# A change to a kernel

A Trainium2 kernel in raw Bass. Each change is traced through the code before it is run; then its result is given, and at the end why.

## The inputs

From the reference program:

~~~python
D_MODEL = 2048
BATCH = 1
SEQ = 256
DEPTH = 2
CHUNK = 64
N_MIXERS = 2
HEAD_DIM = 64
N_HEADS = D_MODEL // HEAD_DIM
N_KV_HEADS = N_HEADS // 8
GROUP = N_HEADS // N_KV_HEADS
WINDOW = 128
WINDOW_CHUNKS = WINDOW // CHUNK
QKV_DIM = (N_HEADS + 2 * N_KV_HEADS) * HEAD_DIM
ROPE_THETA = 10000.0
LRU_WIDTH = D_MODEL
GATE_BLOCKS = 8
GATE_BLOCK_W = LRU_WIDTH // GATE_BLOCKS
CONV_WIDTH = 4
LRU_C = 8.0
D_FF = 4 * D_MODEL
NORM_EPS = 1e-6
NEG_INF = -1e30
kernel_name = "hybrid_swa_sink_rglru_sqrelu_trunk"
_drawn_inputs = setup_inputs
def setup_inputs(seed: int = 0) -> dict:
    key = jax.random.key(seed)
    ks = iter(jax.random.split(key, 32))
    n_a = (DEPTH + N_MIXERS - 1) // N_MIXERS
    n_b = DEPTH // N_MIXERS
    f32 = jnp.float32
    def nrm(shape, fan_in):
        return jax.random.normal(next(ks), shape, f32) * (fan_in ** -0.5)
    def small(shape, s=0.01):
        return jax.random.normal(next(ks), shape, f32) * s
    x = jax.random.normal(next(ks), (BATCH, SEQ, D_MODEL), f32)
    mix_norm = 1.0 + small((DEPTH, D_MODEL), 0.05)
    mlp_norm = 1.0 + small((DEPTH, D_MODEL), 0.05)
    final_norm = 1.0 + small((D_MODEL,), 0.05)
    a_w_qkv = nrm((n_a, D_MODEL, QKV_DIM), D_MODEL)
    a_b_qkv = small((n_a, QKV_DIM))
    a_sinks = jax.random.normal(next(ks), (n_a, N_HEADS), f32) * 0.5
    a_w_o = nrm((n_a, N_HEADS * HEAD_DIM, D_MODEL), N_HEADS * HEAD_DIM)
    a_b_o = small((n_a, D_MODEL))
    b_w_in = nrm((n_b, D_MODEL, 2 * LRU_WIDTH), D_MODEL)
    b_b_in = small((n_b, 2 * LRU_WIDTH))
    b_conv_w = nrm((n_b, CONV_WIDTH, LRU_WIDTH), CONV_WIDTH)
    b_conv_b = small((n_b, LRU_WIDTH))
    b_gate_a_w = nrm((n_b, GATE_BLOCKS, GATE_BLOCK_W, GATE_BLOCK_W), GATE_BLOCK_W)
    b_gate_a_b = small((n_b, LRU_WIDTH))
    b_gate_x_w = nrm((n_b, GATE_BLOCKS, GATE_BLOCK_W, GATE_BLOCK_W), GATE_BLOCK_W)
    b_gate_x_b = small((n_b, LRU_WIDTH))
    u = jax.random.uniform(next(ks), (n_b, LRU_WIDTH), f32, 0.9, 0.999)
    base = u ** (1.0 / LRU_C)
    b_lambda = jnp.log(base) - jnp.log1p(-base)
    b_w_out = nrm((n_b, LRU_WIDTH, D_MODEL), LRU_WIDTH)
    b_b_out = small((n_b, D_MODEL))
    mlp_w_up = nrm((DEPTH, D_MODEL, D_FF), D_MODEL)
    mlp_w_down = nrm((DEPTH, D_FF, D_MODEL), D_FF)
    return {"x": x, "mix_norm": mix_norm, "mlp_norm": mlp_norm, "final_norm": final_norm,
            "a_w_qkv": a_w_qkv, "a_b_qkv": a_b_qkv, "a_sinks": a_sinks, "a_w_o": a_w_o, "a_b_o": a_b_o,
            "b_w_in": b_w_in, "b_b_in": b_b_in, "b_conv_w": b_conv_w, "b_conv_b": b_conv_b,
            "b_gate_a_w": b_gate_a_w, "b_gate_a_b": b_gate_a_b, "b_gate_x_w": b_gate_x_w,
            "b_gate_x_b": b_gate_x_b, "b_lambda": b_lambda, "b_w_out": b_w_out, "b_b_out": b_b_out,
            "mlp_w_up": mlp_w_up, "mlp_w_down": mlp_w_down}
def setup_inputs(seed=0):
    import zlib
    import numpy as np
    out = dict(_drawn_inputs(seed))
    spreads = {}
    factors = {'a_b_qkv': 3.539,
     'a_sinks': 8.0,
     'a_b_o': 3.611,
     'b_b_in': 3.978,
     'b_conv_b': 3.937,
     'b_gate_a_b': 64.0,
     'b_gate_x_b': 29.208,
     'b_b_out': 8.0}
    for name, (base, spread) in spreads.items():
        noise = np.random.default_rng([zlib.crc32(name.encode()), seed]).standard_normal(out[name].shape)
        drawn = base * np.exp(spread * noise) if base else spread * noise
        out[name] = __import__('jax').numpy.asarray(drawn.astype(out[name].dtype))
    for name, factor in factors.items():
        out[name] = (out[name] * factor).astype(out[name].dtype)
    return out
~~~

## The kernel

This version passes the check below. Parts that the changes do not touch are left out, as marked.

~~~python
from contextlib import ExitStack, contextmanager
import numpy as np
import concourse.bass as bass
from concourse import mybir
F32 = mybir.dt.float32
F32R = mybir.dt.float32r
ALU = mybir.AluOpType
ACT = mybir.ActivationFunctionType
AX_X = mybir.AxisListType.X
PART = 128
TOK = 256
D = 2048
KT = D // PART
HEADS = 32
KV_HEADS = 4
HD = 64
D_FF = 4 * D
GROUPS = D_FF // D
GATE_BLOCKS = 8
TAPS = 4
EPS = 1e-6
NEG_BIG = -1e30 * 8.0
SCALE = HD ** -0.5
CH_KT = 4
PAIR_N = 256
CHUNKS = KT // CH_KT
SLOTS = 2 * CHUNKS
Q_QKV = (HEADS + 2 * KV_HEADS) * HD // 512
Q_WO = D // 512
Q_MLP = GROUPS * 2 * (D // 512)
Q_IN = 2 * D // 512
QB_QKV = 0
QB_WO = QB_QKV + Q_QKV
QB_MLP0 = QB_WO + Q_WO
QB_IN = QB_MLP0 + Q_MLP
QB_OUT = QB_IN + Q_IN
QB_MLP1 = QB_OUT + Q_WO
QUADS = QB_MLP1 + Q_MLP
PAIRS = D // PAIR_N
MID_ATT = 0
MID_MLP0 = MID_ATT + PAIRS
MID_LRU = MID_MLP0 + GROUPS * PAIRS
MID_MLP1 = MID_LRU + PAIRS
VEC = {}
# ... lines 45 to 50 left out
VEC_N = _at
def late_done(q):
    return q * SLOTS + 7
class Count:
    def __init__(self, sem):
        self.sem, self.fixed, self.moving = sem, 0, None
    def up(self, instruction):
        instruction.then_inc(self.sem, 1)
        self.fixed += 1
    @property
    def value(self):
        return self.fixed if self.moving is None else self.moving + self.fixed
@contextmanager
def repeat(eng, start, stop, count=None, per_turn=0):
    if count is None:
        with eng.Fori(start, stop) as i:
            yield i
        return
    fixed, moving = count.fixed, count.moving
    with eng.Fori(start, stop) as i:
        turn = (i - start) * per_turn if start else i * per_turn
        count.moving = turn if moving is None else moving + turn
        yield i
        assert count.fixed - fixed == per_turn, (count.fixed - fixed, per_turn)
    count.moving = moving
    count.fixed = fixed + (stop - start) * per_turn
def build(nc, x_l, vec_d, const_d, w_qkv, w_o, w_in, ga_w, gx_w, w_out, w_up, w_down, out_l):
# ... lines 78 to 87 left out
    with ctx:
        def sb(name, shape, dt=F32, at=ctx):
            return at.enter_context(nc.sbuf_tensor(name, shape, dt))
        def sem(name):
            return ctx.enter_context(nc.semaphore(name))
# ... lines 93 to 112 left out
        kpad = sb("kpad", [PART, 2, KV_HEADS, 2, 320], F32R, att)
        vcur = sb("vcur", [PART, 2, 4, 192], F32R, att)
        vraw = sb("vraw", [PART, KV_HEADS, 4, HD], F32, att)
        qz = sb("qz", [PART, 2, 4, 192], F32R, att)
        pt = sb("pt", [PART, 2, 2, 512], F32R, att)
        att.close()
        gate_hi = sb("gate_hi", [PART, 4, PAIR_N], F32R)
        gate_lo = sb("gate_lo", [PART, 4, PAIR_N], F32R)
        xc_split = sb("xc_split", [PART, 2, 2, TOK], F32R)
        gate_raw = sb("gate_raw", [PART, 4, PAIR_N])
        y = sb("y", [PART, 2, TOK])
        ys = sb("ys", [PART, 2, TOK])
        gelu = sb("gelu", [PART, 2, TOK])
        xb = sb("xb", [PART, 2, TOK + TAPS - 1])
        xc = sb("xc", [PART, 2, TOK])
        g_r = sb("g_r", [PART, 2, TOK])
        root_t = sb("root_t", [PART, 2, TOK])
        g_i = sb("g_i", [PART, 2, TOK])
        a_exp = sb("a_exp", [PART, 2, TOK])
        th = sb("th", [PART, 2, TOK])
        decay = sb("decay", [PART, 2, TOK])
        lru = sb("lru", [PART, 12, KT])
        hf = h[:, :, :].rearrange("p k t -> p (k t)")
        prob = hf[:, 0:1024]
        vt = hf[:, 1040:1680].rearrange("p (b t) -> p b t", b=2)
        qa = hf[:, 1680:2192].rearrange("p (b t) -> p b t", b=2)
        qb = hf[:, 2192:2704].rearrange("p (b t) -> p b t", b=2)
        kswap = hf[:, 2704:3216].rearrange("p (b t) -> p b t", b=2)
        stat = hf[:, 3216:3280]
        s_max, s_neg, s_sink, s_esink, s_sum, s_den, s_rden = (stat[:, 8 * i:8 * i + 8] for i in range(7))
        neg_sinks = hf[:, 3280:3344]
        ps = ctx.enter_context(nc.psum_tensor("ps", [PART, 4, 512], F32))
        aux = ctx.enter_context(nc.psum_tensor("aux", [PART, 4, 512], F32))
# ... lines 146 to 156 left out
        dve_step, act_step = sem("dve_step"), sem("act_step")
# ... lines 158 to 160 left out
        rope_in, rotated, rot_read, roped = sem("rope_in"), sem("rotated"), sem("rot_read"), sem("roped")
        kswapped, k_hi, k_ready = sem("kswapped"), sem("k_hi"), sem("k_ready")
        vt_ready, v_transposed, v_read = sem("vt_ready"), sem("v_transposed"), sem("v_read")
        vcur_hi, vcur_ready = sem("vcur_hi"), sem("vcur_ready")
        q_hi, q_ready, scored = sem("q_hi"), sem("q_ready"), sem("scored")
        max_ready, exp_done, probs_ready = sem("max_ready"), sem("exp_done"), sem("probs_ready")
        transposed, pt_hi, pt_ready = sem("transposed"), sem("pt_hi"), sem("pt_ready")
        att_done, att_out_hi = sem("att_done"), sem("att_out_hi")
        gate_loaded, gate_hi_ready, gate_ready = sem("gate_loaded"), sem("gate_hi_ready"), sem("gate_ready")
        gates_done, y_scaled, gelu_ready = sem("gates_done"), sem("y_scaled"), sem("gelu_ready")
        sig_done, decay_in, root_done = sem("sig_done"), sem("decay_in"), sem("root_done")
        y_ready, y_sq, z_ready, y_tanh = sem("y_ready"), sem("y_sq"), sem("z_ready"), sem("y_tanh")
        x_scaled, xb_ready, tap_ready, gated = sem("x_scaled"), sem("xb_ready"), sem("tap_ready"), sem("gated")
        xc_ready, xc_hi, xc_lo = sem("xc_ready"), sem("xc_hi"), sem("xc_lo")
        scanned, lru_out, lru_hi = sem("scanned"), sem("lru_out"), sem("lru_hi")
        lam_abs, lam_exp = sem("lam_abs"), sem("lam_exp")
        hg_ready, final_ready, stored = sem("hg_ready"), sem("final_ready"), sem("stored")
        def col(name, i):
            return vec[:, bass.ds(VEC[name] + i, 1)]
        def bc2(ap):
            return ap.unsqueeze(1).to_broadcast([PART, 2, TOK])
        def h_pair(j):
            return h[:, bass.ds(j * 2, 2), :]
        block = ctx.enter_context(nc.Block())
        @block.sync
        def _(sp):
            def load(q, half_i, s, view, row_tile, column):
                if not (isinstance(q, int) and q == 0):
                    sp.wait_ge(lo_ready, (q - 1) * SLOTS + half_i * CHUNKS + s + 1)
                slot = half_i * CHUNKS + s
                sp.dma_start(w_raw[:, slot, :, :],
                             view[:, bass.ds(row_tile + s * CH_KT, CH_KT), bass.ds(column, PAIR_N)]
                             ).then_inc(raw_loaded[slot], 16)
            def load_quad(q, view, row_tile, column, column_b=None):
                for s in range(CHUNKS):
                    load(q, 0, s, view, row_tile, column)
                for s in range(CHUNKS):
                    load(q, 1, s, view, row_tile, column + PAIR_N if column_b is None else column_b)
            sp.dma_start(vec[:, :], vec_d).then_inc(vec_loaded, 16)
            for s in range(CHUNKS):
# ... lines 201 to 209 left out
            def load_mlp(base, layer):
                with sp.Fori(0, GROUPS) as g:
                    with sp.Fori(0, 4) as i:
                        load_quad(g * 8 + i + base, up_v[layer], 0, g * D + i * 512)
                    with sp.Fori(0, 4) as i:
                        load_quad(g * 8 + i + (base + 4), down_v[layer], g * KT, i * 512)
            load_mlp(QB_MLP0, 0)
            def load_lru(n):
                load_quad(n + QB_IN, in_v, 0, n * PAIR_N, n * PAIR_N + D)
                if not isinstance(n, int):
                    sp.wait_ge(gate_ready, n)
                sp.dma_start(gate_raw[:, 0:2, :], ga_v[:, bass.ds(n * 2, 2), :]).then_inc(gate_loaded, 16)
                sp.dma_start(gate_raw[:, 2:4, :], gx_v[:, bass.ds(n * 2, 2), :]).then_inc(gate_loaded, 16)
            load_lru(0)
            with sp.Fori(1, GATE_BLOCKS) as n:
                load_lru(n)
            with sp.Fori(0, Q_WO) as i:
# ... lines 227 to 233 left out
        def _(pool):
            nc.gpsimd.memset(ones[:, :], 1.0).then_inc(consts_set, 1)
            nc.gpsimd.memset(eps[:, :], EPS).then_inc(consts_set, 1)
            for buf in (kpad[:, 0], kpad[:, 1]):
                nc.gpsimd.memset(buf.bitcast(F32), 0.0).then_inc(zeros_set, 1)
            nc.gpsimd.memset(vcur[:, :, :, :].bitcast(F32), 0.0).then_inc(zeros_set, 1)
            nc.gpsimd.memset(qz[:, :, :, :].bitcast(F32), 0.0).then_inc(zeros_set, 1)
            pool.wait_ge(mid_ready, MID_MLP0)
            pool.dma_start(h[:, :, :], x_l[:, :, :]).then_inc(x_again, 16)
        @block.scalar
        def _(act):
            step = Count(act_step)
            def split_hi(q, half_i, s, used=None):
                slot = half_i * CHUNKS + s
                act.wait_ge(raw_loaded[slot], (q + 1) * 16)
                if used is not None:
                    act.wait_ge(wts_used, used)
                elif not (isinstance(q, int) and q == 0 and half_i == 0):
                    act.wait_ge(wts_used, (q * 2 + half_i - 1) * CHUNKS + s + 1)
                nc.scalar.activation(w_hi[:, s, :, :], w_raw[:, slot, :, :], ACT.Copy).then_inc(hi_ready, 1)
            def next_hi(q, half_i, s):
                split_hi(q, 1, s) if half_i == 0 else split_hi(q + 1, 0, s)
            def copy_half(q, half_i, bias=None, done=None):
                act.wait_ge(wts_used, (q * 2 + half_i + 1) * CHUNKS if done is None else done)
                if not (isinstance(q, int) and q == 0 and half_i == 0):
                    act.wait_ge(psum_free, q * 2 + half_i)
                src = ps[:, 2 * half_i:2 * half_i + 2, TOK:2 * TOK]
                if bias is None:
                    nc.scalar.activation(half[:, :, :], src, ACT.Copy).then_inc(half_copied, 1)
                    return
                name, j = bias
                nc.scalar.activation(half[:, 0, :], src[:, 0, :], ACT.Identity, bias=col(name, j * 2))
                nc.scalar.activation(half[:, 1, :], src[:, 1, :], ACT.Identity,
                                     bias=col(name, j * 2 + 1)).then_inc(half_copied, 1)
            def late_hi(q):
                split_hi(q, 1, 3, late_done(q))
            def norm_operand(j, ready, gain):
                act.wait_ge(h_ready, ready)
                act.wait_ge(acc_ready, ready)
                nc.scalar.activation(sq[:, :, :], h_pair(j), ACT.Square).then_inc(sq_ready, 1)
                for b in range(2):
                    last = nc.scalar.activation(xn[:, 0, bass.ds(j * 2 + b, 1), :], h[:, bass.ds(j * 2 + b, 1), :],
                                                ACT.Copy, scale=col(gain, j * 2 + b))
                last.then_inc(xn_hi, 1)
            def root(n):
                act.wait_ge(stats_done, n + 1)
                nc.scalar.activation(rms[:, :], x3[:, 0:TOK], ACT.Sqrt, bias=eps[:, :], scale=1.0 / D
                                     ).then_inc(rms_ready, 1)
            def residual(q, half_i, j, bias=None, norm=None, done=None):
                copy_half(q, half_i, bias, done)
                if norm is not None:
                    n, gain = norm
                    norm_operand(j, j + (8 * (n - 1) + 1), gain)
# ... lines 287 to 298 left out
            def roped_hi(j):
                act.wait_ge(roped, j + 2)
                nc.scalar.activation(qz[:, 0, :, :].rearrange("p b (c t) -> p b c t", c=3)[:, :, 0:3:2, :],
                                     qa[:, :, :].rearrange("p b (t c x) -> p (b t) c x", t=2, c=2),
                                     ACT.Copy).then_inc(q_hi, 1)
            def pt_split_hi(j):
                act.wait_ge(transposed, j + 1)
                nc.scalar.activation(pt[:, 0, :, :], xs, ACT.Copy).then_inc(pt_hi, 1)
            def softmax_exp(j, b):
                act.wait_ge(max_ready, j + 1)
                if b == 0:
                    nc.scalar.activation(s_esink, s_sink, ACT.Exp)
                for m in range(4 * b, 4 * b + 4):
                    last = nc.scalar.activation(prob[:, m * PART:(m + 1) * PART],
                                                xs[:, b, (m % 4) * PART:(m % 4 + 1) * PART], ACT.Exp,
                                                bias=s_neg[:, m:m + 1], scale=SCALE, accum_out=s_sum[:, m:m + 1])
                last.then_inc(exp_done, 1)
            def att_hi(j):
                act.wait_ge(att_done, j + 1)
                nc.scalar.activation(mid[:, 0, bass.ds(j * 2, 2), :], x0.rearrange("p (b t) -> p b t", b=2),
                                     ACT.Copy).then_inc(att_out_hi, 1)
            def vcur_split_hi(g):
                nc.scalar.activation(vcur[:, 0, :, HD:2 * HD], vraw[:, g, :, :], ACT.Copy).then_inc(vcur_hi, 1)
# ... lines 322 to 353 left out
            def attention_stages(q, half_i, j):
                next_hi(q, half_i, 0)
                if half_i == 0:
                    act.wait_ge(v_read, 1)
                    vcur_split_hi(q - 2)
                next_hi(q, half_i, 1)
                pt_split_hi(j - 1)
                roped_hi(j)
                next_hi(q, half_i, 2)
                att_hi(j - 1)
                softmax_exp(j, 0)
            def attention_step(q, half_i, j):
                attention_stages(q, half_i, j)
                copy_half(q, half_i)
                softmax_exp(j, 1)
                next_hi(q, half_i, 3)
# ... lines 370 to 378 left out
            def residual_step(q, half_i, j, bias=None, norm=None):
                for s in range(3):
                    next_hi(q, half_i, s)
                residual(q, half_i, j, bias, norm)
                next_hi(q, half_i, 3)
# ... lines 384 to 387 left out
            def up_step(q, half_i, j, relus, norm=None):
                for s in range(3):
                    next_hi(q, half_i, s)
                if norm is not None:
                    root(norm)
                copy_half(q, half_i)
                act.wait_ge(relu_ready, relus + 1)
                nc.scalar.activation(mid[:, 0, bass.ds(j * 2, 2), :], u[:, :, :], ACT.Square).then_inc(mid_hi, 1)
                next_hi(q, half_i, 3)
            def mlp(base, norm, gain, relus):
                def up_quad(q, i, r, norm=None):
                    up_step(q, 0, i * 2, r, norm)
                    up_step(q, 1, i * 2 + 1, r + 1)
# ... lines 401 to 420 left out
            def gate_sigmoids(n):
                act.wait_ge(gates_done, n + 1)
                for b in range(2):
                    nc.scalar.activation(g_r[:, b, :], aux[:, 0, b * TOK:(b + 1) * TOK], ACT.Sigmoid,
                                         bias=col("ga_b", n * 2 + b))
                for b in range(2):
                    last = nc.scalar.activation(g_i[:, b, :], aux[:, 1, b * TOK:(b + 1) * TOK], ACT.Sigmoid,
                                                bias=col("gx_b", n * 2 + b))
                last.then_inc(sig_done, 1)
            def decay_tanh(n):
                act.wait_ge(sig_done, n + 1)
                for b in range(2):
                    nc.scalar.activation(th[:, b, :], g_r[:, b, :], ACT.Tanh,
                                         scale=lru[:, 1, bass.ds(n * 2 + b, 1)])
            def decay_exp(n):
                for b in range(2):
                    last = nc.scalar.activation(a_exp[:, b, :], g_r[:, b, :], ACT.Exp,
                                                scale=lru[:, 0, bass.ds(n * 2 + b, 1)])
                last.then_inc(decay_in, 1)
            def y_bias_and_square(n):
                act.wait_ge(y_scaled, n + 1)
                if not (isinstance(n, int) and n == 0):
                    act.wait_ge(gelu_ready, n)
                for b in range(2):
                    last = nc.scalar.activation(y[:, b, :], u[:, b, :], ACT.Identity, bias=col("b_in", n * 2 + b))
                last.then_inc(y_ready, 1)
                act.wait_ge(y_ready, n + 1)
                nc.scalar.activation(ys[:, :, :], y[:, :, :], ACT.Square, scale=0.044715 ** 0.5).then_inc(y_sq, 1)
            def y_tanh_step(n):
                act.wait_ge(z_ready, n + 1)
                nc.scalar.activation(ys[:, :, :], ys[:, :, :], ACT.Tanh, scale=0.7978845608028654).then_inc(y_tanh, 1)
            def roots(n):
                act.wait_ge(decay_in, n + 1)
                nc.scalar.activation(root_t[:, :, :], th[:, :, :], ACT.Sqrt).then_inc(root_done, 1)
            def lru_split_hi(n):
                act.wait_ge(lru_out, n + 1)
                nc.scalar.activation(mid[:, 0, bass.ds(n * 2, 2), :], v[:, :, :], ACT.Copy).then_inc(lru_hi, 1)
            def gate_split_hi(n):
                act.wait_ge(gate_loaded, (n + 1) * 32)
                if not (isinstance(n, int) and n == 0):
                    act.wait_ge(gates_done, n)
                nc.scalar.activation(gate_hi[:, :, :], gate_raw[:, :, :], ACT.Copy).then_inc(gate_hi_ready, 1)
            def conv_first_tap(n):
                act.wait_ge(x_scaled, n + 1)
                for b in range(2):
                    last = nc.scalar.activation(xb[:, b, TAPS - 1:], u[:, b, :], ACT.Identity,
                                                bias=col("b_in", n * 2 + (KT + b)))
                last.then_inc(xb_ready, 1)
                act.wait_ge(xb_ready, n + 1)
                for b in range(2):
                    last = nc.scalar.activation(xc[:, b, :], xb[:, b, 0:TOK], ACT.Identity,
                                                bias=col("conv_b", n * 2 + b), scale=col("conv_w", n * 2 + b))
                last.then_inc(tap_ready, 1)
            def xc_split_hi(n):
                act.wait_ge(xc_ready, n + 1)
                nc.scalar.activation(xc_split[:, 0, :, :], xc[:, :, :], ACT.Copy).then_inc(xc_hi, 1)
            def lru_quad(q, n, before, recur):
                if before:
                    conv_first_tap(n - 1)
                next_hi(q, 0, 0)
                if recur:
                    roots(n - 2)
                if isinstance(n, int) and n == 0:
                    act.wait_ge(lam_abs, 1)
                    nc.scalar.activation(lru[:, 3, :], lru[:, 2, :], ACT.Exp, scale=-1.0).then_inc(lam_exp, 1)
                    root(2)
                next_hi(q, 0, 1)
                if before:
                    xc_split_hi(n - 1)
                next_hi(q, 0, 2)
                copy_half(q, 0)
                next_hi(q, 0, 3)
                if recur:
                    lru_split_hi(n - 2)
                y_bias_and_square(n)
                next_hi(q, 1, 0)
                if before:
                    gate_sigmoids(n - 1)
                gate_split_hi(n)
                if before:
                    decay_tanh(n - 1)
                y_tanh_step(n)
                next_hi(q, 1, 1)
                if before:
                    decay_exp(n - 1)
                next_hi(q, 1, 2)
                copy_half(q, 1)
                next_hi(q, 1, 3)
            lru_quad(QB_IN, 0, False, False)
            lru_quad(QB_IN + 1, 1, True, False)
            with act.Fori(2, GATE_BLOCKS) as n:
                lru_quad(n + QB_IN, n, True, True)
            q, n = QB_OUT, GATE_BLOCKS - 1
            conv_first_tap(n)
            next_hi(q, 0, 0)
            xc_split_hi(n)
            roots(n - 1)
            next_hi(q, 0, 1)
            lru_split_hi(n - 1)
            next_hi(q, 0, 2)
            gate_sigmoids(n)
            decay_tanh(n)
            decay_exp(n)
            roots(n)
            lru_split_hi(n)
            late_hi(q)
            residual(q, 0, 0, ("b_out", 0), (3, "mlp1"), late_done(q))
# ... lines 528 to 531 left out
            last = mlp(QB_MLP1, 3, "mlp1", GROUPS * PAIRS)
            def final_step(q, half_i, j, more=True):
                if more:
                    for s in range(3):
# ... lines 536 to 551 left out
            nc.scalar.activation(rms[:, 0:1], eps[:, :], ACT.Sqrt)
            final_step(last + 3, 1, 7, False)
            root(4)
        @block.vector
        def _(dve):
            step = Count(dve_step)
            def then(ins):
                step.up(ins)
                dve.wait_ge(dve_step, step.value)
            def split_lo(q, half_i, s):
                slot = half_i * CHUNKS + s
                dve.wait_ge(hi_ready, (q * 2 + half_i) * CHUNKS + s + 1)
                nc.vector.tensor_tensor(w_lo[:, s, :, :], w_raw[:, slot, :, :], w_hi[:, s, :, :].bitcast(F32),
                                        ALU.subtract).then_inc(lo_ready, 1)
            def next_lo(q, half_i, s):
                split_lo(q, 1, s) if half_i == 0 else split_lo(q + 1, 0, s)
            def add_halves(q, half_i):
                dve.wait_ge(half_copied, q * 2 + half_i + 1)
                nc.vector.tensor_tensor(u[:, :, :], ps[:, 2 * half_i:2 * half_i + 2, 0:TOK], half[:, :, :],
                                        ALU.add).then_inc(psum_free, 1)
                dve.wait_ge(psum_free, q * 2 + half_i + 1)
            def sum_squares():
                return nc.vector.tensor_tensor(acc[:, :, :], acc[:, :, :], sq[:, :, :], ALU.add)
            def inverse_root(n):
                dve.wait_ge(rms_ready, n + 1)
                then(nc.vector.reciprocal(rstd[:, :], rms[:, :]))
                then(nc.vector.memset(acc[:, :, :], 0.0))
            def norm_operand(j, ready, gain):
                dve.wait_ge(xn_hi, ready + 8)
                for b in range(2):
                    last = nc.vector.scalar_tensor_tensor(
                        xn[:, 1, bass.ds(j * 2 + b, 1), :], in0=h[:, bass.ds(j * 2 + b, 1), :],
                        scalar=col(gain, j * 2 + b), in1=xn[:, 0, bass.ds(j * 2 + b, 1), :].bitcast(F32),
                        op0=ALU.mult, op1=ALU.subtract)
                last.then_inc(xn_ready, 1)
                dve.wait_ge(sq_ready, ready + 8)
                sum_squares().then_inc(acc_ready, 1)
            def residual(q, half_i, j, norm=None):
                add_halves(q, half_i)
                add = nc.vector.tensor_tensor(h_pair(j), h_pair(j), u[:, :, :], ALU.add)
                if norm is not None:
                    n, gain = norm
                    add.then_inc(h_ready, 1)
                    norm_operand(j, j + (8 * (n - 1) + 1), gain)
            def residual_step(q, half_i, j, norm=None):
                for s in range(3):
                    next_lo(q, half_i, s)
                residual(q, half_i, j, norm)
                next_lo(q, half_i, 3)
# ... lines 601 to 617 left out
            def scale_and_bias(q, half_i, tile, out_a, out_b):
                add_halves(q, half_i)
                then(nc.vector.tensor_tensor(u[:, :, :], u[:, :, :], bc2(rstd[:, :]), ALU.mult))
                nc.vector.tensor_scalar(out_a, u[:, 0, :], col(tile[0], tile[1]), None, ALU.add)
                return nc.vector.tensor_scalar(out_b, u[:, 1, :], col(tile[0], tile[1] + 1), None, ALU.add)
            def rope_input(q, half_i, j):
                scale_and_bias(q, half_i, ("b_qkv", j * 2), u[:, 0, :], u[:, 1, :]).then_inc(rope_in, 1)
            def rope(n):
                dve.wait_ge(rotated, n + 1)
                nc.vector.tensor_tensor(qb, x3.rearrange("p (b t) -> p b t", b=2), bc2(sin), ALU.mult
                                        ).then_inc(rot_read, 1)
                then(nc.vector.tensor_tensor(qa, u[:, :, :], bc2(cos), ALU.mult))
                nc.vector.tensor_tensor(qa, qa, qb, ALU.add).then_inc(roped, 1)
            def q_split_lo(j):
                dve.wait_ge(q_hi, j + 1)
                qc = qz[:, :, :, :].rearrange("p h b (c t) -> p h b c t", c=3)
                nc.vector.tensor_tensor(qc[:, 1, :, 0:3:2, :],
                                        qa[:, :, :].rearrange("p b (t c x) -> p (b t) c x", t=2, c=2),
                                        qc[:, 0, :, 0:3:2, :].bitcast(F32), ALU.subtract).then_inc(q_ready, 1)
            def softmax_max(j):
                dve.wait_ge(scored, j + 1)
                first = xs.rearrange("p b (t a c x) -> p b t a c x", t=2, a=2, c=2)
                then(nc.vector.memset(first[0:HD, :, 0, :, 0, :], NEG_BIG))
                then(nc.vector.reduce_max(s_max, xs.rearrange("p b (m k) -> p (b m) k", k=PART), AX_X))
                then(nc.vector.scalar_tensor_tensor(s_neg, in0=s_max, scalar=-SCALE,
                                                    in1=neg_sinks[:, bass.ds(j * 8, 8)], op0=ALU.mult, op1=ALU.min))
                nc.vector.tensor_tensor(s_sink, vec[:, bass.ds(VEC["sinks"] + j * 8, 8)], s_neg, ALU.add
                                        ).then_inc(max_ready, 1)
            def softmax_scale(j):
                dve.wait_ge(exp_done, j * 2 + 2)
                p8 = prob.rearrange("p (m k) -> p m k", k=PART)
                then(nc.vector.tensor_tensor(s_den, s_sum, s_esink, ALU.add))
                then(nc.vector.reciprocal(s_rden, s_den))
                nc.vector.tensor_tensor(p8, p8, s_rden.unsqueeze(2).to_broadcast([PART, 8, PART]), ALU.mult
                                        ).then_inc(probs_ready, 1)
            def pt_split_lo(j):
                dve.wait_ge(pt_hi, j + 1)
                nc.vector.tensor_tensor(pt[:, 1, :, :], xs, pt[:, 0, :, :].bitcast(F32), ALU.subtract
                                        ).then_inc(pt_ready, 1)
            def att_lo(j):
                dve.wait_ge(att_out_hi, j + 1)
                nc.vector.tensor_tensor(mid[:, 1, bass.ds(j * 2, 2), :], x0.rearrange("p (b t) -> p b t", b=2),
                                        mid[:, 0, bass.ds(j * 2, 2), :].bitcast(F32), ALU.subtract
                                        ).then_inc(mid_ready, 1)
            def vcur_split_lo(g):
                dve.wait_ge(vcur_hi, g + 1)
                nc.vector.tensor_tensor(vcur[:, 1, :, HD:2 * HD], vraw[:, g, :, :],
                                        vcur[:, 0, :, HD:2 * HD].bitcast(F32), ALU.subtract
                                        ).then_inc(vcur_ready, 1)
# ... lines 667 to 706 left out
            def attention_stages(q, half_i, j):
                next_lo(q, half_i, 0)
                if half_i == 0:
                    vcur_split_lo(q - 2)
                next_lo(q, half_i, 1)
                pt_split_lo(j - 1)
                rope(j + 1)
                q_split_lo(j)
                next_lo(q, half_i, 2)
                att_lo(j - 1)
                softmax_max(j)
            def attention_step(q, half_i, j):
                attention_stages(q, half_i, j)
                rope_input(q, half_i, j + 1)
                softmax_scale(j)
                next_lo(q, half_i, 3)
# ... lines 723 to 736 left out
            def up_step(q, half_i, j, relus, norm=None):
                for s in range(3):
                    next_lo(q, half_i, s)
                if norm is not None:
                    inverse_root(norm)
                add_halves(q, half_i)
# ... lines 743 to 753 left out
                def up_quad(q, i, r, norm=None):
                    up_step(q, 0, i * 2, r, norm)
                    up_step(q, 1, i * 2 + 1, r + 1)
# ... lines 757 to 776 left out
            def softplus_of_minus_lambda():
                lam = vec[:, VEC["lam"]:VEC["lam"] + KT]
                r = [lru[:, i, :] for i in range(12)]
                then(nc.vector.tensor_scalar(r[4], lam, -1.0, None, ALU.mult))
                nc.vector.tensor_tensor(r[2], lam, r[4], ALU.max).then_inc(lam_abs, 1)
                dve.wait_ge(lam_exp, 1)
                then(nc.vector.tensor_scalar(r[5], r[3], 2.0, None, ALU.add))
                then(nc.vector.reciprocal(r[6], r[5]))
                then(nc.vector.tensor_tensor(r[7], r[3], r[6], ALU.mult))
                then(nc.vector.tensor_tensor(r[8], r[7], r[7], ALU.mult))
                then(nc.vector.tensor_scalar(r[9], r[8], 1.0 / 17, None, ALU.mult))
                for k in (15, 13, 11, 9, 7, 5, 3):
                    then(nc.vector.scalar_tensor_tensor(r[9], in0=r[9], scalar=1.0 / k, in1=r[8],
                                                        op0=ALU.add, op1=ALU.mult))
                then(nc.vector.scalar_tensor_tensor(r[10], in0=r[9], scalar=1.0, in1=r[7],
                                                    op0=ALU.add, op1=ALU.mult))
                then(nc.vector.tensor_scalar(r[11], r[4], 0.0, 0.5, ALU.max, ALU.mult))
                then(nc.vector.tensor_tensor(r[11], r[11], r[10], ALU.add))
                nc.vector.tensor_scalar(lru[:, 0, :], r[11], -16.0, None, ALU.mult)
                then(nc.vector.tensor_scalar(lru[:, 1, :], r[11], 8.0, None, ALU.mult))
            def gate_input(n):
                dve.wait_ge(sig_done, n + 1)
                nc.vector.tensor_tensor(g_i[:, :, :], g_i[:, :, :], xc[:, :, :], ALU.mult).then_inc(gated, 1)
            def decay_terms(n):
                dve.wait_ge(decay_in, n + 1)
                then(nc.vector.scalar_tensor_tensor(decay[:, :, :], in0=a_exp[:, :, :], scalar=1.0,
                                                    in1=th[:, :, :], op0=ALU.add, op1=ALU.mult))
                then(nc.vector.tensor_scalar(decay[:, :, :], decay[:, :, :], -1.0, 1.0, ALU.mult, ALU.add))
            def recurrence(n):
                dve.wait_ge(root_done, n + 1)
                then(nc.vector.scalar_tensor_tensor(a_exp[:, :, :], in0=a_exp[:, :, :], scalar=1.0,
                                                    in1=root_t[:, :, :], op0=ALU.add, op1=ALU.mult))
                then(nc.vector.tensor_tensor(g_i[:, :, :], g_i[:, :, :], a_exp[:, :, :], ALU.mult))
                for b in range(2):
                    ins = nc.vector.tensor_tensor_scan(v[:, b, :], decay[:, b, :], g_i[:, b, :], 0.0,
                                                       ALU.mult, ALU.add)
                ins.then_inc(scanned, 1)
            def recurrent_output(n):
                dve.wait_ge(scanned, n + 1)
                nc.vector.scalar_tensor_tensor(v[:, :, :], in0=v[:, :, :], scalar=0.5, in1=gelu[:, :, :],
                                               op0=ALU.mult, op1=ALU.mult).then_inc(lru_out, 1)
            def gelu_argument(n):
                dve.wait_ge(y_sq, n + 1)
                nc.vector.scalar_tensor_tensor(ys[:, :, :], in0=ys[:, :, :], scalar=1.0, in1=y[:, :, :],
                                               op0=ALU.add, op1=ALU.mult).then_inc(z_ready, 1)
            def gelu_product(n, outs):
                dve.wait_ge(y_tanh, n + 1)
                if outs is not None:
                    dve.wait_ge(lru_out, outs)
                nc.vector.scalar_tensor_tensor(gelu[:, :, :], in0=ys[:, :, :], scalar=1.0, in1=y[:, :, :],
                                               op0=ALU.add, op1=ALU.mult).then_inc(gelu_ready, 1)
            def lru_split_lo(n):
                dve.wait_ge(lru_hi, n + 1)
                nc.vector.tensor_tensor(mid[:, 1, bass.ds(n * 2, 2), :], v[:, :, :],
                                        mid[:, 0, bass.ds(n * 2, 2), :].bitcast(F32), ALU.subtract
                                        ).then_inc(mid_ready, 1)
            def gate_split_lo(n):
                dve.wait_ge(gate_hi_ready, n + 1)
                nc.vector.tensor_tensor(gate_lo[:, :, :], gate_raw[:, :, :], gate_hi[:, :, :].bitcast(F32),
                                        ALU.subtract).then_inc(gate_ready, 1)
            def scaled(q, half_i):
                add_halves(q, half_i)
                return nc.vector.tensor_tensor(u[:, :, :], u[:, :, :], bc2(rstd[:, :]), ALU.mult)
            def conv(n):
                dve.wait_ge(tap_ready, n + 1)
                for tap in range(1, TAPS):
                    for b in range(2):
                        last = nc.vector.scalar_tensor_tensor(
                            xc[:, b, :], in0=xb[:, b, tap:tap + TOK], scalar=col("conv_w", n * 2 + (b + tap * KT)),
                            in1=xc[:, b, :], op0=ALU.mult, op1=ALU.add)
                    if tap < TAPS - 1:
                        then(last)
                last.then_inc(xc_ready, 1)
            def xc_split_lo(n):
                dve.wait_ge(xc_hi, n + 1)
                nc.vector.tensor_tensor(xc_split[:, 1, :, :], xc[:, :, :], xc_split[:, 0, :, :].bitcast(F32),
                                        ALU.subtract).then_inc(xc_lo, 1)
            def lru_quad(q, n, before, recur):
                next_lo(q, 0, 0)
                if before:
                    conv(n - 1)
                if isinstance(n, int) and n == 0:
                    softplus_of_minus_lambda()
                    then(nc.vector.memset(xb[:, :, 0:TAPS - 1], 0.0))
                    inverse_root(2)
                next_lo(q, 0, 1)
                if before:
                    xc_split_lo(n - 1)
                if recur:
                    recurrence(n - 2)
                next_lo(q, 0, 2)
                if recur:
                    recurrent_output(n - 2)
                if before:
                    gelu_product(n - 1, n - 1 if recur else None)
                scaled(q, 0).then_inc(y_scaled, 1)
                next_lo(q, 0, 3)
                if recur:
                    lru_split_lo(n - 2)
                gelu_argument(n)
                next_lo(q, 1, 0)
                gate_split_lo(n)
                if before:
                    gate_input(n - 1)
                next_lo(q, 1, 1)
                next_lo(q, 1, 2)
                scaled(q, 1).then_inc(x_scaled, 1)
                next_lo(q, 1, 3)
                if before:
                    decay_terms(n - 1)
            lru_quad(QB_IN, 0, False, False)
            lru_quad(QB_IN + 1, 1, True, False)
            with repeat(dve, 2, GATE_BLOCKS, step, 6) as n:
                lru_quad(n + QB_IN, n, True, True)
            q, n = QB_OUT, GATE_BLOCKS - 1
            next_lo(q, 0, 0)
            conv(n)
            xc_split_lo(n)
            recurrence(n - 1)
            recurrent_output(n - 1)
            gelu_product(n, n)
            next_lo(q, 0, 1)
            lru_split_lo(n - 1)
            next_lo(q, 0, 2)
            gate_input(n)
            decay_terms(n)
            recurrence(n)
            recurrent_output(n)
            lru_split_lo(n)
            next_lo(q, 0, 3)
            residual(q, 0, 0, (3, "mlp1"))
            residual_step(q, 1, 1, (3, "mlp1"))
            with dve.Fori(1, Q_WO) as i:
                residual_step(i + QB_OUT, 0, i * 2, (3, "mlp1"))
                residual_step(i + QB_OUT, 1, i * 2 + 1, (3, "mlp1"))
            last = mlp(QB_MLP1, 3, "mlp1", GROUPS * PAIRS)
            def final_step(q, half_i, j, more=True):
                if more:
                    for s in range(3):
                        next_lo(q, half_i, s)
                add_halves(q, half_i)
                nc.vector.tensor_tensor(h_pair(j), h_pair(j), u[:, :, :], ALU.add).then_inc(h_ready, 1)
                dve.wait_ge(sq_ready, j + 33)
                sum_squares().then_inc(acc_ready, 1)
                if more:
                    next_lo(q, half_i, 3)
# ... lines 923 to 925 left out
            final_step(last + 3, 0, 6)
            final_step(last + 3, 1, 7, False)
            inverse_root(4)
            dve.wait_ge(hg_ready, PAIRS)
# ... lines 930 to 934 left out
        def _(pe):
            def products(q, half_i, s, operand, ready_sem, ready):
                pe.wait_ge(lo_ready, (q * 2 + half_i) * CHUNKS + s + 1)
                if s == 0 and not (isinstance(q, int) and q == 0):
                    pe.wait_ge(psum_free, q * 2 + half_i - 1)
                pe.wait_ge(ready_sem, ready + 2 * s + 2)
                for b in range(2):
                    bank = ps[:, 2 * half_i + b, :]
                    for k in range(CH_KT):
                        kt = s * CH_KT + k
                        cols = slice(b * PART, b * PART + PART)
                        nc.tensor.matmul(bank[:, :], w_hi[:, s, k, cols], operand[:, :, kt, :],
                                         start=kt == 0, stop=False)
                        last = nc.tensor.matmul(bank[:, TOK:2 * TOK], w_lo[:, s, k, cols], operand[:, 0, kt, :],
                                                start=False, stop=kt == KT - 1)
                last.then_inc(wts_used, 1)
            def pair(q, half_i, operand, ready_sem, ready, between=None):
                for s in range(CHUNKS):
                    products(q, half_i, s, operand, ready_sem, ready)
                    if between and s in between:
                        between[s]()
            def quad(q, operand, ready_sem, ready, between=None, between_b=None):
                pair(q, 0, operand, ready_sem, ready, between)
                pair(q, 1, operand, ready_sem, ready, between_b)
            def three(out, hi_w, lo_w, hi_x, lo_x, first, last):
                nc.tensor.matmul(out, hi_w, hi_x, start=first, stop=False)
                nc.tensor.matmul(out, hi_w, lo_x, start=False, stop=False)
                return nc.tensor.matmul(out, lo_w, hi_x, start=False, stop=last)
            def stats(n):
                pe.wait_ge(acc_ready, 8 * (n + 1))
                nc.tensor.matmul(x3[:, 0:TOK], ones[:, :], acc[:, 0, :], start=True, stop=False)
                nc.tensor.matmul(x3[:, 0:TOK], ones[:, :], acc[:, 1, :], start=False, stop=True
                                 ).then_inc(stats_done, 1)
            def rotate(n):
                pe.wait_ge(rope_in, n + 1)
                nc.tensor.matmul(x3, swap, u[:, :, :], start=True, stop=True).then_inc(rotated, 1)
            def transpose_v():
                pe.wait_ge(vt_ready, 1)
                for b in range(2):
                    for c in range(4):
                        last = nc.tensor.transpose(xs[:, b, c * PART:(c + 1) * PART], vt[:, b, HD * c:HD * c + PART],
                                                   ident)
                last.then_inc(v_transposed, 1)
# ... lines 978 to 994 left out
            def transpose_probs(j):
                pe.wait_ge(probs_ready, j + 1)
                for b in range(2):
                    for t in range(2):
                        for a in range(2):
                            m = 4 * b + 2 * t + a
                            at = a * TOK + t * PART
                            last = nc.tensor.transpose(xs[:, b, at:at + PART], prob[:, m * PART:(m + 1) * PART], ident)
                last.then_inc(transposed, 1)
# ... lines 1004 to 1022 left out
            def after1(j, with_before):
                if with_before:
                    transpose_probs(j - 1)
                rotate(j + 1)
            def after2(j, g, g_before):
                if g_before is not None:
                    attend(j - 1, g_before)
                scores(j, g)
            def attention_pair(q, half_i, j, g, g_before):
                pair(q, half_i, *qkv, {1: lambda: after1(j, g_before is not None), 2: lambda: after2(j, g, g_before)})
# ... lines 1033 to 1036 left out
            def late_quad(q, operand, between):
                for half_i, s in ((0, 0), (0, 1), (0, 2), (1, 0), (1, 1), (1, 2), (0, 3), (1, 3)):
                    products(q, half_i, s, *operand)
                    if (half_i, s) in between:
                        between[half_i, s]()
            def last_heads():
                transpose_probs(PAIRS - 1)
                attend(PAIRS - 1, KV_HEADS - 1)
# ... lines 1045 to 1086 left out
def _rope_tables():
    half = HD // 2
    freqs = (np.float32(10000.0) ** (-np.arange(half, dtype=np.float32) / np.float32(half))).astype(np.float32)
    ang = np.arange(TOK, dtype=np.float32)[:, None] * freqs[None, :]
    p = np.arange(PART)
    cos = np.cos(ang).astype(np.float32).T[p % half]
    sin = np.sin(ang).astype(np.float32).T[p % half] * np.where(p % HD < half, -1.0, 1.0)[:, None]
    swap = np.zeros((PART, PART), np.float32)
    swap[p, p ^ half] = 1.0
    return np.concatenate([cos, sin, swap, np.eye(PART)], axis=1).astype(np.float32)
def _columns(a):
    return np.asarray(a).reshape(-1, PART).T
def kernel(**inputs):
# ... lines 1100 to 1114 left out
    args = [nc.dram_tensor(n, v.shape, mybir.dt.from_np(v.dtype), kind="ExternalInput").ap()
            for n, v in arrays.items()]
    out = nc.dram_tensor("out_l", (PART, KT, TOK), F32, kind="ExternalOutput").ap()
# ... lines 1118 to 1122 left out
~~~

## The check

Each version is built for the chip and then run in the instruction-level simulator with its race detector on. The run must end, and the outputs must be finite and agree with the reference within bounds. A version can fail by a data race, a semaphore race, a deadlock, NaN or inf, wrong values, a read of memory that it has not written, or a refusal by the build. The simulator fills memory that was never written with NaN and refuses most reads of bytes that still belong to an earlier tile.

## Change 1, to the kernel above

~~~diff
--- before.py
+++ after.py
@@ -122,7 +122,7 @@
         gate_raw = sb("gate_raw", [PART, 4, PAIR_N])
         y = sb("y", [PART, 2, TOK])
         ys = sb("ys", [PART, 2, TOK])
-        gelu = sb("gelu", [PART, 2, TOK])
+        gelu = sb("gelu", [PART, 2, 2, TOK])
         xb = sb("xb", [PART, 2, TOK + TAPS - 1])
         xc = sb("xc", [PART, 2, TOK])
         g_r = sb("g_r", [PART, 2, TOK])
@@ -490,16 +490,16 @@
                 next_hi(q, 0, 2)
                 copy_half(q, 0)
                 next_hi(q, 0, 3)
-                if recur:
-                    lru_split_hi(n - 2)
                 y_bias_and_square(n)
                 next_hi(q, 1, 0)
+                y_tanh_step(n)
                 if before:
                     gate_sigmoids(n - 1)
                 gate_split_hi(n)
                 if before:
                     decay_tanh(n - 1)
-                y_tanh_step(n)
+                if recur:
+                    lru_split_hi(n - 2)
                 next_hi(q, 1, 1)
                 if before:
                     decay_exp(n - 1)
@@ -811,19 +811,19 @@
                     ins = nc.vector.tensor_tensor_scan(v[:, b, :], decay[:, b, :], g_i[:, b, :], 0.0,
                                                        ALU.mult, ALU.add)
                 ins.then_inc(scanned, 1)
-            def recurrent_output(n):
+            def recurrent_output(n, parity):
                 dve.wait_ge(scanned, n + 1)
-                nc.vector.scalar_tensor_tensor(v[:, :, :], in0=v[:, :, :], scalar=0.5, in1=gelu[:, :, :],
+                nc.vector.scalar_tensor_tensor(v[:, :, :], in0=v[:, :, :], scalar=0.5, in1=gelu[:, parity, :, :],
                                                op0=ALU.mult, op1=ALU.mult).then_inc(lru_out, 1)
             def gelu_argument(n):
                 dve.wait_ge(y_sq, n + 1)
                 nc.vector.scalar_tensor_tensor(ys[:, :, :], in0=ys[:, :, :], scalar=1.0, in1=y[:, :, :],
                                                op0=ALU.add, op1=ALU.mult).then_inc(z_ready, 1)
-            def gelu_product(n, outs):
+            def gelu_product(n, parity, reused):
                 dve.wait_ge(y_tanh, n + 1)
-                if outs is not None:
-                    dve.wait_ge(lru_out, outs)
-                nc.vector.scalar_tensor_tensor(gelu[:, :, :], in0=ys[:, :, :], scalar=1.0, in1=y[:, :, :],
+                if reused:
+                    dve.wait_ge(lru_out, n - 1)
+                nc.vector.scalar_tensor_tensor(gelu[:, parity, :, :], in0=ys[:, :, :], scalar=1.0, in1=y[:, :, :],
                                                op0=ALU.add, op1=ALU.mult).then_inc(gelu_ready, 1)
             def lru_split_lo(n):
                 dve.wait_ge(lru_hi, n + 1)
@@ -851,57 +851,56 @@
                 dve.wait_ge(xc_hi, n + 1)
                 nc.vector.tensor_tensor(xc_split[:, 1, :, :], xc[:, :, :], xc_split[:, 0, :, :].bitcast(F32),
                                         ALU.subtract).then_inc(xc_lo, 1)
-            def lru_quad(q, n, before, recur):
-                next_lo(q, 0, 0)
+            def lru_quad(q, n, parity, before, recur):
                 if before:
                     conv(n - 1)
+                next_lo(q, 0, 0)
                 if isinstance(n, int) and n == 0:
                     softplus_of_minus_lambda()
                     then(nc.vector.memset(xb[:, :, 0:TAPS - 1], 0.0))
                     inverse_root(2)
-                next_lo(q, 0, 1)
                 if before:
                     xc_split_lo(n - 1)
+                next_lo(q, 0, 1)
+                next_lo(q, 0, 2)
+                scaled(q, 0).then_inc(y_scaled, 1)
+                next_lo(q, 0, 3)
+                gelu_argument(n)
+                next_lo(q, 1, 0)
                 if recur:
                     recurrence(n - 2)
-                next_lo(q, 0, 2)
+                if before:
+                    gate_input(n - 1)
                 if recur:
-                    recurrent_output(n - 2)
-                if before:
-                    gelu_product(n - 1, n - 1 if recur else None)
-                scaled(q, 0).then_inc(y_scaled, 1)
-                next_lo(q, 0, 3)
+                    recurrent_output(n - 2, parity)
+                gate_split_lo(n)
+                gelu_product(n, parity, recur)
+                next_lo(q, 1, 1)
                 if recur:
                     lru_split_lo(n - 2)
-                gelu_argument(n)
-                next_lo(q, 1, 0)
-                gate_split_lo(n)
-                if before:
-                    gate_input(n - 1)
-                next_lo(q, 1, 1)
                 next_lo(q, 1, 2)
                 scaled(q, 1).then_inc(x_scaled, 1)
                 next_lo(q, 1, 3)
                 if before:
                     decay_terms(n - 1)
-            lru_quad(QB_IN, 0, False, False)
-            lru_quad(QB_IN + 1, 1, True, False)
-            with repeat(dve, 2, GATE_BLOCKS, step, 6) as n:
-                lru_quad(n + QB_IN, n, True, True)
+            lru_quad(QB_IN, 0, 0, False, False)
+            lru_quad(QB_IN + 1, 1, 1, True, False)
+            with repeat(dve, 1, GATE_BLOCKS // 2, step, 12) as two:
+                lru_quad(two * 2 + QB_IN, two * 2, 0, True, True)
+                lru_quad(two * 2 + (QB_IN + 1), two * 2 + 1, 1, True, True)
             q, n = QB_OUT, GATE_BLOCKS - 1
+            conv(n)
             next_lo(q, 0, 0)
-            conv(n)
             xc_split_lo(n)
             recurrence(n - 1)
-            recurrent_output(n - 1)
-            gelu_product(n, n)
+            recurrent_output(n - 1, 0)
             next_lo(q, 0, 1)
             lru_split_lo(n - 1)
             next_lo(q, 0, 2)
             gate_input(n)
             decay_terms(n)
             recurrence(n)
-            recurrent_output(n)
+            recurrent_output(n, 1)
             lru_split_lo(n)
             next_lo(q, 0, 3)
             residual(q, 0, 0, (3, "mlp1"))
~~~

### Trace

1. Hunks in order.
 - `gelu` grows from `[PART, 2, TOK]` to `[PART, 2, 2, TOK]`.
 - ACT `lru_quad`: `lru_split_hi(n - 2)` moves from before `y_bias_and_square(n)` to after `decay_tanh(n - 1)`. `y_tanh_step(n)` moves ahead of `gate_sigmoids(n - 1)`.
 - DVE `recurrent_output` and `gelu_product` take a `parity`. The latter waits `lru_out >= n - 1` if `reused`.
 - DVE `lru_quad`: `conv(n-1)` goes first. `recurrence(n-2)` and `recurrent_output` move from the 0,1/0,2 area to after `next_lo(q, 1, 0)`, around `gate_input(n-1)`. `gelu_product` becomes that of n itself, in its own quad. `lru_split_lo(n-2)` follows `next_lo(q, 1, 1)`.
 - The loop is `repeat(dve, 1, 4, step, 12)` with two quads a turn.
 - Tail: conv first, no `gelu_product`, parities 0 and 1.

2. Space. The tensors after `att.close()` take the room of the closed attention set: kpad 20480 + vcur 6144 + vraw 4096 + qz 6144 + pt 8192 = 45056 bytes per partition. The printed later set was four of 4096 (16384), ten of 2048 (20480), xb 2072, lru 768, in all 39704. With 2048 more it is 41752, still under 45056, so on the printed lines the peak does not move.

3. Loop and counts. With `two` = 1, 2, 3 the blocks are 2,3 / 4,5 / 6,7, matching ACT's `Fori(2, GATE_BLOCKS)`. `then` calls per recurring quad: conv 2, recurrence 2, decay_terms 2 = 6, so 12 a turn. The assertion holds, and `(i - start) * per_turn` starts from 0 at `two` = 1. This closes.

4. Does gelu keep its data? Block 2: `recurrent_output(0, 0)` reads gelu half 0, written by `gelu_product(0, 0, False)` in quad 0. Then `gelu_product(2, 0, True)` waits `lru_out >= 1`, the increment of that read. Block 7: `recurrent_output(5, 1)`, then a wait for 6, met by outputs 0 to 5. The tail reads half 0 for block 6 and half 1 for block 7. Each wait is for the latest of a single incrementer. The read of half 0 in quad 2 follows the write of quad 0 through `gelu_ready`, on which ACT's `y_bias_and_square(1)` waits before `y_sq`, and DVE waits on that. Closed.

5. Are `y` and `ys` reused too early? `y_bias_and_square(n)` waits `gelu_ready >= n`, now met in quad n-1. `gelu_argument(n)` waits `y_sq`, `y_tanh_step(n)` waits `z_ready`, and `gelu_product(n)` waits `y_tanh`. Closed by these waits.

6. Can the new order stall? In quad n ACT meets `z_ready >= n+1`, which DVE gives before `next_lo(q, 1, 0)`. Then ACT meets `gates_done >= n`, then `lru_out >= n-1`, the latter after `sig_done`. DVE meets `root_done >= n-1` (ACT's `roots(n-2)`, early in the quad), then `sig_done >= n`, then `scanned`. `gate_split_lo(n)` waits for `gate_hi_ready`, which ACT increments before `lru_split_hi`. Neither engine's list needs the other's later item. The body of `gates` on TensorE is left out; its operands, xc split of n-1 and gate split of n-1, are both finished by DVE before the `sig_done` wait. No cycle appears in the printed lines.

7. `u` and `xc`. `conv_first_tap(n-1)` reads `u` after `x_scaled >= n`. DVE's `conv(n-1)` waits `tap_ready`, before `scaled(q, 0)` overwrites `u`. `xc` of n-2 is last read by `gate_input(n-2)`, which precedes `x_scaled` in the same queue, and VectorE is strict FIFO; `conv_first_tap(n-1)` writes xc after that semaphore and after `add_halves` waited on DVE itself. No new exposure there.

8. `v`. The scan of n-2 writes `v` in quad n. ACT's read of n-3 is ordered through `lru_hi`, on which `lru_split_lo(n-3)` waits in quad n-1; that DVE read itself precedes the scan by a whole group of instructions with waits. Nothing new.

9. `th` and `a_exp`. `decay_tanh(n-1)` overwrites `th`. Its readers of n-2 are `roots(n-2)` earlier on ACT and `decay_terms(n-2)` at the end of quad n-1, whose instructions are waited by `then`; ACT passes `y_scaled >= n+1` later. `decay_exp(n-1)` overwrites `a_exp`, which `recurrence(n-2)` both reads and writes. ACT now passes `lru_split_hi(n-2)` with `act.wait_ge(lru_out, n + 1)` of its own argument (n-1) just before, and `lru_out` follows the scan. Closed.

10. Is `g_i` protected likewise? There is one `g_i`, `[PART, 2, TOK]`, without parity. ACT's `gate_sigmoids(n-1)` writes `g_i[:, b, :]`, waiting only `act.wait_ge(gates_done, n + 1)` with its argument n-1. DVE's `recurrence(n-2)` runs `g_i[:, :, :] * a_exp` in place and then scans `g_i[:, b, :]`. Formerly `recurrence(n-2)` preceded `scaled(q, 0).then_inc(y_scaled, 1)`, and ACT passed `y_bias_and_square(n)` with `y_scaled >= n+1` before the sigmoids, so the `then` waits and queue position put the recurrence ahead.

11. Trip n = 2 in the new code. DVE: y_scaled reaches 3, then `gelu_argument(2)` makes z_ready 3, then `next_lo(q, 1, 0)`, then `recurrence(0)` on g_i of block 0. ACT: y_scaled 3, y_sq, `next_hi(q, 1, 0)`, z_ready 3, y_tanh, then `gate_sigmoids(1)` at gates_done 2. The last DVE event ACT has waited for is `gelu_argument(2)`, before the recurrence. `lru_split_hi(0)`, whose `lru_out >= 1` would order them, comes after the sigmoids.

12. Could `gates_done >= 2` imply the recurrence through TensorE, whose `gates` lines are left out? The recurrence's own increments are `dve_step` (DVE's private count) and `scanned`. The next DVE item, `gate_input(1)`, waits `sig_done >= 2`, which only the sigmoids give. Any later DVE increment on which gates might depend would then be a deadlock, and no increment in between reaches TensorE in the printed lines. So `gates_done` carries no order after the recurrence.

13. Consequence. The ACT writes of block 1's sigmoids and the DVE read-modify-write and scan of block 0's `g_i` are unordered. The Trainium skill's architecture overview says engines run in parallel and synchronise only through semaphores, and names unsynced access to one memory a hazard. If the sigmoids land first, block 0's gated input is lost as well. The pattern repeats for n = 3 to 7.

14. Tail: ACT's `lru_split_hi(6)` precedes `gate_sigmoids(7)`, so `lru_out >= 7` orders recurrence(6) there. Only the in-loop order is at fault.

15. Weighing. Counts, gelu parity, space and waiting cycles close. `g_i` stays unordered on every schedule, so the race detector is expected to report it at block 2's quad, before any comparison of values. The wrong values that could follow rank second.

Verdict before the run: it fails with a data race (chance of passing: 4 in 100).

### Result

The version failed with a data race.

~~~text
RaceCondition: Single-core race (core 0)
READ(g_i) without proper synchronization with prior op WRITE(g_i) which is Activation instruction #698, but this READ is only synchronized with Activation instructions through #694.
Prior Instruction I-2283 : ACT Activation out=[dt.float32@g_i_set:[[512, 128], [1, 256]]] in=[dt.float32@aux_set+512:[[2048, 128], [1, 256]], dt.float32@vec_set:R[Activation_tmp_2281][[356, 128], [1, 1]], 1, 0] func=ActivationFunctionType.Sigmoid 
Current Instruction I-4959 : DVE TensorTensor wait:S[dve_step]>=R[DVE_tmp_4956] out=[dt.float32@g_i_set:[[512, 128], [1, 512]]] in=[dt.float32@g_i_set:[[512, 128], [1, 512]], dt.float32@a_exp_set:[[512, 128], [1, 512]]] op=AluOpType.mult  update:S[dve_step]++1
~~~

## Trying a fix

Steps 10 to 13 found this. ACT #698 (I-2283) is `gate_sigmoids` writing `g_i`, b = 0; DVE I-4959 is the `g_i` multiply in `recurrence`, ordered only through ACT #694. The sigmoids of block n must wait for scan n-1: `scanned >= n` counts exactly that.

~~~diff
--- before.py
+++ after.py
@@ -424,4 +424,6 @@
                     nc.scalar.activation(g_r[:, b, :], aux[:, 0, b * TOK:(b + 1) * TOK], ACT.Sigmoid,
                                          bias=col("ga_b", n * 2 + b))
+                if not (isinstance(n, int) and n == 0):
+                    act.wait_ge(scanned, n)
                 for b in range(2):
                     last = nc.scalar.activation(g_i[:, b, :], aux[:, 1, b * TOK:(b + 1) * TOK], ACT.Sigmoid,
~~~

`scanned` rises on the second scan of a block, after every DVE access to the old `g_i`, so the next sigmoids follow it. The new risk is a cycle, but `recurrence(n - 2)` needs only `root_done` from ACT's `roots(n - 2)` and `next_hi(q, 1, 0)`, both ahead of the sigmoids, and `gate_input(n - 1)` comes after the scan. Block 0 skips the wait, and the tail meets it already. No space or step count changes. A second hidden race remains the main doubt. Chance of passing: 90 in 100.

The patched version passed the check.

The patched version passes, so its order satisfies the race detector and the values agree; it was not run on a chip. The patch cures the fault. It gives up the overlap of the `g_i` sigmoids with the previous recurrence; those into `g_r` stay free. "Must" holds only while `g_i` is one tile. The forecast's "needs only" is false: `dve.wait_ge(y_sq, n + 1)` and `half_copied` also stand before that recurrence, both met by ACT items ahead of the sigmoids.

## Why change 1 failed

Before the change, `recurrence(n - 2)` stood ahead of `scaled(q, 0).then_inc(y_scaled, 1)`, and ACT passed `y_bias_and_square(n)`, which waits `y_scaled`, before the sigmoids. `y_scaled` was not alone: ACT's `lru_split_hi(n - 2)`, with its wait for `lru_out`, and the `gelu_ready` wait in `y_bias_and_square(n)` also stood ahead of the sigmoids, and both increments came after the recurrence. The change lost all three orders. The recurrence moved behind the increment of `y_scaled`, `gelu_ready >= n` is met in quad n-1, and the `lru_out` wait moved behind the sigmoids.

The deciding rule is in the code and the architecture page of the Trainium skill: engines run in parallel and only semaphores order them. A chip could overwrite `g_i` early too.

The trace in hindsight. The trace's forecast was right, and steps 10 to 12 hold and decided it. The space sum (39704 + 2048 = 41752 against 45056), the 12 `then` calls a turn and the `lru_out` values recount correctly. Steps 6 and 12 rested partly on the left-out `gates` lines. Step 12 excludes any DVE increment after the wait on `sig_done`, and the message settles the recurrence's own: sigmoids that waited through `gates` for the recurrence could not have come before its multiply. That the first report falls in block 2's quad is likely, not named by the message. The pass of the patched version bears out that step 6 found no cycle, also with the added wait.

To carry over. When a consumer of a single-buffered tile is moved later within a pipelined loop, find the semaphores that placed it before the other engine's next overwrite, and check that at least one is still incremented after the consumer and waited for ahead of the overwrite.
